# A change to a kernel

A Trainium2 kernel in raw Bass. Each change is traced through the code before it is run; then its result is given, and at the end why.

## The inputs

From the reference program:

~~~python
D_MODEL = 1024
BATCH = 1
SEQ = 256
DEPTH = 2
GRID_W = 64
CTX_LEN = 256
HEAD_DIM = 64
MIX_W = D_MODEL
Q_BLOCK = 128
ROPE_THETA = 10000.0
DIFF_HEADS = MIX_W // 2 // (2 * HEAD_DIM)
DIFF_QK = DIFF_HEADS * 2 * HEAD_DIM
DIFF_V = DIFF_HEADS * 2 * HEAD_DIM
GQA_HEADS = MIX_W // 2 // HEAD_DIM
GQA_KV_HEADS = max(1, GQA_HEADS // 4)
GQA_GROUP = GQA_HEADS // GQA_KV_HEADS
GQA_Q = GQA_HEADS * HEAD_DIM
GQA_KV_W = GQA_KV_HEADS * HEAD_DIM
AB_Q = DIFF_QK + GQA_Q
AB_KV = DIFF_QK + DIFF_V + 2 * GQA_KV_W
AB_OUT = DIFF_V + GQA_Q
WINDOW = 128
WIN_HEADS = MIX_W // 2 // HEAD_DIM
WIN_KV_HEADS = max(1, WIN_HEADS // 4)
WIN_GROUP = WIN_HEADS // WIN_KV_HEADS
WIN_Q = WIN_HEADS * HEAD_DIM
WIN_KV_W = WIN_KV_HEADS * HEAD_DIM
NA_HEADS = MIX_W // 2 // HEAD_DIM
NA_W = NA_HEADS * HEAD_DIM
NA_ROWS_MAX = 8
NA_COLS = 16
CD_Q = WIN_Q + NA_W
CD_KV = 2 * WIN_KV_W + 2 * NA_W
CD_OUT = WIN_Q + NA_W
N_GROUPS = 4
EXPERTS_PER_GROUP = 8
TOP_K_IN_GROUP = 2
MOE_BLOCK = 128
def setup_inputs(seed=0):
    out = dict(first_inputs(seed))
    for name, value in second_inputs(seed + 1).items():
        if name != "x":
            out[name + "_2"] = value
    return out
def setup_inputs(seed=0):
    import zlib
    import numpy as np
    out = dict(_drawn_inputs(seed))
    spreads = {}
    factors = {'mod_b': 5.454,
     'diff_lambda': 7.594,
     'diff_subln_g': 52.28,
     'gqa_qk_g': 63.425,
     'cd_w_out': 4.265,
     'win_sink': 40.815,
     'na_rpb': 51.881,
     'moe_b_group': 64.0,
     'moe_b_router': 54.472,
     'attn_sinks_2': 8.0}
    for name, (base, spread) in spreads.items():
        noise = np.random.default_rng([zlib.crc32(name.encode()), seed]).standard_normal(out[name].shape)
        drawn = base * np.exp(spread * noise) if base else spread * noise
        out[name] = jnp.asarray(drawn.astype(out[name].dtype))
    for name, factor in factors.items():
        out[name] = (out[name] * factor).astype(out[name].dtype)
    return out
~~~

## The kernel

This version passes the check below. Parts that the changes do not touch are left out, as marked.

~~~python
from contextlib import ExitStack
import numpy as np
import concourse.bass as bass
from concourse import mybir
ALU = mybir.AluOpType
ACT = mybir.ActivationFunctionType
AX = mybir.AxisListType
F32 = mybir.dt.float32
I32 = mybir.dt.int32
U32 = mybir.dt.uint32
P = 128
D = 1024
KC = D // P
TS = 256
HD = 64
DEPTH = 2
NE = 32
CAP = 64
# ... lines 19 to 21 left out
FFN = 2816
FC = FFN // P
ALPHA = (2.0 * DEPTH) ** 0.25
SCALE = HD ** -0.5
# ... lines 26 to 28 left out
def build_consts():
    parts, at = [], 0
    def add(name, a):
        nonlocal at
        a = np.asarray(a, np.float32).reshape(P, -1)
        CONSTS[name] = (at, a.shape[1])
        parts.append(a)
        at += a.shape[1]
    p = np.arange(P)
# ... lines 38 to 43 stand in the diff
    other = np.where(p % HD < HD // 2, p + HD // 2, p - HD // 2)
# ... lines 45 to 71 left out
def program(nc, A, out):
    stack = ExitStack()
    with stack:
# ... lines 75 to 77 left out
        def sem(name):
            if name not in sems:
                sems[name] = stack.enter_context(nc.semaphore(name))
            return sems[name]
# ... lines 82 to 91 left out
        lng = sb("lng", [P, 4, KC])
        lnb = sb("lnb", [P, 4, KC])
        lng2 = sb("lng2", [P, 4, KC])
        lnb2 = sb("lnb2", [P, 4, KC])
# ... lines 96 to 107 left out
        PS = stack.enter_context(nc.psum_tensor("PS", [P, 8, 512], F32))
# ... lines 109 to 111 left out
        def C(name):
            o, n = CONSTS[name]
            return cst[:, o:o + n]
        def CR(name, n):
            return C(name).rearrange("p (t k) -> p t k", t=n)
        ident = C("ident")
        def carve(at, *shape):
            n = int(np.prod(shape))
            v = W[:, at:at + n]
            names = "abcd"[:len(shape)]
            if len(shape) > 1:
                v = v.rearrange(f"p ({' '.join(names)}) -> p {' '.join(names)}",
                                **{names[i]: shape[i] for i in range(len(shape) - 1)})
            return v
# ... lines 126 to 167 left out
        def slot_of(seq):
            g = 0 if seq < SEG[1] else 1 if seq < SEG[2] else 2
            k = seq - SEG[g]
            return g, seq % RING, seq // RING + 1, k
        def loaded(slot):
# ... lines 173 to 179 stand in the diff
            def __init__(self, eng, name):
                self.eng, self.sem, self.n = eng, sem(name), 0
            def __call__(self, ins):
                self.n += 1
                ins.then_inc(self.sem, 1)
                self.eng.wait_ge(self.sem, self.n)
            def mark(self, ins):
                self.n += 1
                ins.then_inc(self.sem, 1)
# ... lines 189 to 192 left out
        def end_stage(eng, name):
            stage_count[name] = stage_count.get(name, 0) + 1
            eng.drain().then_inc(sem("stage_ended"), 1)
            eng.wait_ge(sem("stage_ended"), 4 * stage_count[name])
# ... lines 197 to 259 left out
        hid2 = carve(0, FC, TS)
# ... lines 261 to 313 left out
        ATT = TMP
# ... lines 315 to 361 left out
        def hv(T, c, buf=None):
            b = h if buf is None else buf
            return b[:, :, c, :] if T == 512 else b[:, 0, c, :]
        X = dict(xrow=carve(0, 4, D), xr=carve(4096, D), xT=carve(5120, KC, CAP), hid=carve(5632, 512),
                 sil=carve(6144, 512), hidT=carve(6656, 4, CAP), ysb=carve(6912, 512), LT=carve(7424, 512),
                 y1=carve(0, 4, D), y2=carve(7680, 4, D), tz=carve(11776, 2, 512))
        wgr = carve(12800, KC, CAP)
        rb = 13312
        R = {}
# ... lines 371 to 378 left out
        def proj_total(L):
            nr, np_ = sum(e["rms"] is not None for e in L), sum(e["rope"] for e in L)
            return dict(mm=len(L), evacuated=len(L), squared=nr, stat=nr, root=nr, normed=nr, rotated=np_, roped=np_)
        def att_total(s):
# ... lines 383 to 399 stand in the diff
        family = {tag: f for f, L in FAMILIES.items() for tag, _ in L}
        def sig(tag, what):
            return sem(f"{family[tag]}_{what}")
        def at(tag, what, v):
            base = 0
            for t, totals in FAMILIES[family[tag]]:
# ... lines 406 to 424 stand in the diff
                w = take(f"mod{l}")
# ... lines 426 to 434 left out
                release(sem("mod_rows"), 12 * l + j + 1)
# ... lines 436 to 449 left out
            def project(tag, L, tile_name, x, wide):
                n_rms = n_rope = 0
                w, cur = None, -1
                def stats(g):
# ... lines 454 to 472 left out
                for g, e in enumerate(L):
# ... lines 474 to 477 left out
                    for c in range(KC):
                        if e["kind"] == "f":
                            T = e["n"]
# ... lines 481 to 499 left out
            def attention(stage):
                U, cu = UNITS[stage], comp_unit[stage]
                for i in range(len(U) + 3):
# ... lines 503 to 520 left out
                    if 0 <= i - 3 < len(U):
# ... lines 522 to 526 left out
                        nk = u["n"] // P
# ... lines 528 to 537 left out
            def subln():
                for m in range(4):
                    pe.wait_ge(sem("subln_squared"), m + 1)
                    pe.matmul(PS[:, m, :], C("mean_p"), carve(m * 512, 512), start=True, stop=True)\
                      .then_inc(sem("subln_stat"), 1)
                end_stage(pe, "pe")
            def out_proj(tag, tile_name, T, x):
# ... lines 545 to 552 stand in the diff
                        release(*at(tag, "mm", g + 1))
            def front(l):
                tag, U = f"front_{l}", PAIRS[l]
                w, cur = None, -1
                def dense(g):
                    nonlocal w, cur
                    e = FRONT[g]
                    if e["tile"] != cur:
                        w, cur = take(tag), e["tile"]
# ... lines 562 to 567 stand in the diff
                        else:
                            mm = pe.matmul(PS[:, D_PS[g % 2], 0:e["n"]], h[:, 0, c, e["tt"] * P:e["tt"] * P + P],
# ... lines 570 to 575 left out
                for d in range(SLOTS):
# ... lines 577 to 600 left out
                    if d in value_at:
# ... lines 602 to 607 left out
                        for kc in range(n // P):
                            for i in range(2):
                                mm = pe.matmul(PS[HD * i:HD * i + HD, V_PS[v % 2], 0:P], u["v"][i][kc],
# ... lines 611 to 616 stand in the diff
                    if c == 0:
                        pe.wait_ge(*at(tag, "z", per_chunk(c + 7)))
                    o = PS[:, 0, 0:T].rearrange("p (s t) -> p s t", s=2) if T == 512 else PS[:, 0, 0:T]
                    mm = pe.matmul(o, C("mean_d"), hv(T, c), start=(c == 0), stop=(c == KC - 1))
                mm.then_inc(sig(tag, "mean"), 1)
                for c in range(KC):
                    pe.wait_ge(*at(tag, "squared", c + 1))
                    mm = pe.matmul(PS[:, 1, 0:T], C("mean_d"), carve(14848 + (c % 2) * 512, T),
                                   start=(c == 0), stop=(c == KC - 1))
                    mm.then_inc(sig(tag, "var"), 1)
                if last:
                    end_stage(pe, "pe")
            def moe(l):
                T = 512 if l == 0 else TS
# ... lines 631 to 642 left out
                def turn_rows(k):
                    hf, tt = divmod(k, nt)
# ... lines 645 to 671 left out
                  .then_inc(sem("orders"), 1)
# ... lines 673 to 687 left out
                with engine_loop(pe, 0, pairs) as i:
                    for s in range(2):
# ... lines 690 to 693 left out
                        b0 = pe.value_load(tab_i[0:1, bass.ds(i * 2 + s + BI + 1, 1)], min_val=0, max_val=NBLK - 1)
# ... lines 695 to 706 stand in the diff
                                mm = pe.matmul(PS[CAP:P, 2, :], X["xT"][:, c, :], w3[:, c, :],
# ... lines 708 to 727 stand in the diff
                                                   w2[:, c, h2 * 512:h2 * 512 + 512], start=(c == 0), stop=(c == 3),
                                                   skip_group_check=True)
# ... lines 730 to 736 stand in the diff
                            pe.wait_ge(*at(f"moe{l}", "z", k - 3))
# ... lines 738 to 755 stand in the diff
                tag = f"branch_{l}"
                for b, y in enumerate((ya2, cv2, yc2)):
# ... lines 758 to 771 left out
                        mm.then_inc(sig(tag, "mm"), 1)
# ... lines 773 to 779 stand in the diff
                    nm = min(4, FC - 4 * j)
                    for part, nm_ in ((0, f"ffn_gate_{l}"), (1, f"ffn_up_{l}")):
                        w = take(nm_)
                        for m in range(nm):
                            k = 4 * j + m
                            if j and part == 0:
# ... lines 786 to 811 stand in the diff
            link = Chain(act, "act_link")
            loads = [(h[:, 0], A["xT"]), (h[:, 1], A["ctxT"]),
                     (modb[:, :, :], A["mod_bT"]), (lng[:, :, :], A["ln_gT"]), (lnb[:, :, :], A["ln_bT"]),
# ... lines 815 to 907 left out
            def front(l):
# ... lines 909 to 922 left out
                for d in range(SLOTS):
# ... lines 924 to 936 left out
                    if d in score_at:
# ... lines 938 to 943 left out
                        for i in range(2):
                            p = Sm2[:, v % 2, i, 0:n]
                            ins = act.activation(p, p, ACT.Exp, bias=small[:, 8 + b + i:9 + b + i], scale=SCALE,
                                                 accum_out=small[:, 16 + b + i:17 + b + i])
                        ins.then_inc(sig(tag, "exp"), 1)
            def subln():
                for m in range(4):
                    act.activation(carve(m * 512, 512), oT[:, m, :], ACT.Square).then_inc(sem("subln_squared"), 1)
# ... lines 952 to 956 left out
            def gated(tag, l, T):
# ... lines 958 to 961 left out
                for g in range(KC):
                    act.wait_ge(*at(tag, "mm", g + 1))
# ... lines 964 to 972 stand in the diff
                    if c >= 2:
                        act.wait_ge(*at(tag, "var", c - 1))
                    o = carve(14848 + (c % 2) * 512, T)
                    if T == 512:
                        o = o.rearrange("p (s t) -> p s t", s=2)
                    act.activation(o, hv(T, c), ACT.Square).then_inc(sig(tag, "squared"), 1)
                act.wait_ge(*at(tag, "var", KC))
                act.wait_ge(*at(tag, "squared", KC))
                act.activation(carve(14848, T), PS[:, 1, 0:T], ACT.Sqrt, bias=C("eps_ln")).then_inc(sig(tag, "std"), 1)
                for c in range(KC):
                    act.wait_ge(*at(tag, "scaled", c + 1))
                    act.activation(hv(T, c), hv(T, c), ACT.Identity, scale=gain[:, c:c + 1], bias=bias[:, c:c + 1])\
                       .then_inc(sig(tag, "normed"), 1)
                if last:
                    end_stage(act, "act")
            def moe(l):
                T = 512 if l == 0 else TS
# ... lines 990 to 993 left out
                act.activation(X["LT"][:, 0:T], PS[:, 2, 0:T], ACT.Copy).then_inc(sem("logit_rows_copied"), 1)
                r1 = 0 if l == 0 else 8
                for k in range(2 * nt):
                    hf, tt = divmod(k, nt)
# ... lines 998 to 1005 left out
# ... lines 1006 to 1012 stand in the diff
                block_in()
                act.dma_start(X["xr"][0:CAP, :], Xd[CAP:2 * CAP, :]).then_inc(sem(f"xr_landed{l}"), 16)
                pairs = act.value_load(np_i[0:1, 0:1], min_val=1, max_val=NE // 2)
                with engine_loop(act, 0, pairs) as i:
                    for s in range(2):
                        n = act.value_load(tab_i[0:1, bass.ds(i * 2 + s + NI, 1)], min_val=1, max_val=8)
                        b0 = act.value_load(tab_i[0:1, bass.ds(i * 2 + s + BI + 1, 1)], min_val=0, max_val=NBLK - 1)
                        with engine_loop(act, 0, n) as k:
# ... lines 1021 to 1062 stand in the diff
                tag = f"branch_{l}"
# ... lines 1064 to 1070 stand in the diff
                    act.wait_ge(*at(tag, "mm", 8 * j + m + 1))
# ... lines 1072 to 1078 stand in the diff
        def _(dve):
# ... lines 1080 to 1085 left out
            dve.tensor_reduce(neglam[:, 1:3], carve(256, 2, HD), AX.X, ALU.add).then_inc(sem("lam_dot"), 1)
# ... lines 1087 to 1112 left out
            def modulate(l, shift, T, tag=None):
                for c in range(KC):
                    if tag:
                        dve.wait_ge(*at(tag, "normed", c + 1))
                    for s in range(T // TS):
                        ins = dve.tensor_scalar(a[:, s, c, :], h[:, s, c, :], mods[:, l, (shift + 1) * KC + c, s:s + 1],
# ... lines 1119 to 1197 left out
            def front(l):
# ... lines 1199 to 1210 left out
                for d in range(SLOTS + 1):
                    if d in score_at:
# ... lines 1213 to 1218 left out
                        for i in range(2):
                            ins = dve.scalar_tensor_tensor(out=Sm2[:, v % 2, i, 0:n], in0=u["mask"], scalar=u["slope"][i],
# ... lines 1221 to 1246 left out
            def subln():
# ... lines 1248 to 1254 left out
                end_stage(dve, "dve")
# ... lines 1256 to 1272 stand in the diff
                if T == 512:
                    o = o.rearrange("p (s t) -> p s t", s=2)
                for c in range(KC):
                    dve.tensor_tensor(hv(T, c), hv(T, c), o, ALU.subtract).then_inc(sig(tag, "centred"), 1)
                dve.wait_ge(*at(tag, "std", 1))
                link(dve.reciprocal(carve(14848, T), carve(14848, T)))
                r = carve(14848, T)
                if T == 512:
                    r = r.rearrange("p (s t) -> p s t", s=2)
                for c in range(KC):
                    dve.tensor_tensor(hv(T, c), hv(T, c), r, ALU.mult).then_inc(sig(tag, "scaled"), 1)
            def moe(l):
                T = 512 if l == 0 else TS
# ... lines 1286 to 1301 left out
                for t in range(nt):
                    ins = dve.tensor_tensor(R["em"][:, t, :].rearrange("p (g e) -> p g e", g=4),
# ... lines 1304 to 1306 left out
                for t in range(nt):
                    ins = dve.max(R["emx"][:, t, :], R["em"][:, t, :])
                link(ins)
                for t in range(nt):
                    ins = dve.max_index(eidx[:, t, :], R["emx"][:, t, :], R["em"][:, t, :])
# ... lines 1312 to 1335 left out
                dve.wait_ge(sem("orders"), l + 1)
# ... lines 1337 to 1350 left out
                SL = PS[:, 1, 0:NE * nt].rearrange("p (t e) -> p t e", e=NE)
                for k in range(2):
                    ins = dve.tensor_tensor(R["tmp"][:, k, 0:nt, :], A2[:, k], SL, ALU.mult)
                link(ins)
                for k in range(2):
                    ins = dve.tensor_reduce(R["dd"][:, k, 0:nt], R["tmp"][:, k, 0:nt, :], AX.X, ALU.add)
# ... lines 1357 to 1368 left out
                with engine_loop(dve, 0, pairs) as i:
                    for s in range(2):
                        n = dve.value_load(tab_i[0:1, bass.ds(i * 2 + s + NI, 1)], min_val=1, max_val=8)
                        b0 = dve.value_load(tab_i[0:1, bass.ds(i * 2 + s + BI + 1, 1)], min_val=0, max_val=NBLK - 1)
# ... lines 1373 to 1395 stand in the diff
                        hh = h[:, s, 4 * hf:4 * hf + 4, (tt % 2) * P:(tt % 2) * P + P]
                        gate = mods[:, l, 5 * KC + 4 * hf:5 * KC + 4 * hf + 4, s:s + 1]
                        link(dve.tensor_tensor(tz, ps, gate.to_broadcast([P, 4, P]), ALU.mult))
                        dve.scalar_tensor_tensor(out=hh, in0=hh, scalar=ALPHA, in1=tz, op0=ALU.mult, op1=ALU.add)\
                           .then_inc(sig(f"moe{l}", "z"), 1)
# ... lines 1401 to 1403 left out
                end_stage(dve, "dve")
            project("proj0", PROJ[0])
            end_stage(dve, "dve")
# ... lines 1407 to 1413 stand in the diff
# ... lines 1414 to 1416 left out
                                         in1=CR("nbhd", 2), op0=ALU.mult, op1=ALU.add)
# ... lines 1418 to 1424 stand in the diff
                front(l)
                tag = f"branch_{l}"
                for b in range(3):
                    dve.wait_ge(*at(tag, "gates", b + 1))
                    for m in range(KC):
# ... lines 1430 to 1433 left out
                        else:
                            link(dve.tensor_tensor(mt2[:, m % 2, :], G2[b][:, m, :], PS[:, m, 0:TS], ALU.mult))
# ... lines 1436 to 1443 stand in the diff
                    nm = min(4, FC - 4 * j)
# ... lines 1445 to 1456 stand in the diff
            def idle(n):
                for _ in range(n):
                    end_stage(pool, "pool")
            def moe(l):
                T = 512 if l == 0 else TS
                nt = T // P
                pool.sem_inc(sem(f"y_stored{l}"), 32)
                pool.sem_inc(sem(f"y_copied{l}"), 1)
                pool.sem_inc(sem(f"w13_done{l}"), 1)
                pool.sem_inc(sem(f"w2_done{l}"), 1)
                pool.wait_ge(sem("dest"), l + 1)
                pool.wait_ge(sem("rows_copied"), 8 if l == 0 else 12)
                for tt in range(nt):
# ... lines 1470 to 1483 stand in the diff
            pool.memset(zeros, 0.0).then_inc(sem("zero_rows"), 1)
            pool.wait_ge(sem("zero_rows"), 1)
            for b in range(13):
                pool.dma_start(Xd[b * 256:b * 256 + 256, :].rearrange("(p r) n -> p r n", p=P),
                               zeros.unsqueeze(1).to_broadcast([P, 2, D])).then_inc(sem("blocks_zeroed"), 16)
            for b in range(NBLK * CAP // 256):
                pool.dma_start(Yd[b * 256:b * 256 + 256, :].rearrange("(p r) n -> p r n", p=P),
                               zeros.unsqueeze(1).to_broadcast([P, 2, D])).then_inc(sem("outs_zeroed"), 16)
            pool.wait_ge(sem("blocks_zeroed"), 16 * 13)
# ... lines 1493 to 1499 stand in the diff
                g, slot, n, k = slot_of(seq)
                name, view, src = tiles[seq]
# ... lines 1502 to 1584 left out
~~~

## The check

Each version is built for the chip and then run in the instruction-level simulator with its race detector on. The run must end, and the outputs must be finite and agree with the reference within bounds. A version can fail by a data race, a semaphore race, a deadlock, NaN or inf, wrong values, a read of memory that it has not written, or a refusal by the build. The simulator fills memory that was never written with NaN and refuses most reads of bytes that still belong to an earlier tile.

## Change 1, to the kernel above

~~~diff
--- before.py
+++ after.py
@@ -38,6 +38,7 @@
     add("ident", np.eye(P))
     add("ones", np.ones((P, P)))
     add("mean_d", np.full((P, P), 1.0 / D))
+    add("minus_mean_d", np.full((P, P), -1.0 / D))
     add("mean_p", np.full((P, P), 1.0 / P))
     add("mean_h", (p[:, None] // HD == p[None, :] // HD) / HD)
     add("before", p[:, None] < p[None, :])
@@ -173,7 +174,7 @@
             return sem(f"tile_loaded_{slot}")
         def moe_loaded(l, slot):
             return sem(f"expert_tile_loaded_{l}_{slot}")
-        used = []
+        used = {}
         def engine_loop(eng, start, end):
             return nc.Fori(start, end, engines=[eng.engine], hint_back_edge=True)
         class Chain:
@@ -383,17 +384,17 @@
             u, j = len(UNITS[s]), len(comp_unit[s])
             return dict(scores=j, max=j, exp=j, probs=u, transposed=u, turned=u, pv=u, out=u)
         NORM = dict(mean=1, squared=KC, var=KC, std=1, centred=KC, scaled=KC, normed=KC)
-        MIX = dict(NORM, mm=KC, gated=KC, z=KC)
+        LN = dict(mm=KC, gated=0, z=KC, squared=KC, summed=KC - 1, squares=KC - 2, stats=2, roots=2, var=1,
+                  near=2, centred=KC - 2, scaled=KC, normed=KC)
         FAMILIES = {
             "projection": [("proj0", proj_total(PROJ[0])), ("proj1", proj_total(PROJ[1]))],
             "attention": [(s, att_total(s)) for s in ("att0", "att1")],
             "front": [(f"front_{l}", dict(mm=len(FRONT), evacuated=len(FRONT), doubled=1, scores=NP_, shifted=NP_, masked=NP_,
                                           exp=NP_, probs=NP_, turned=NP_, weights=NP_, pv=NP_, out=NP_, convolved=4))
                       for l in range(DEPTH)],
-            "norm": [("mix0", MIX), ("moe0", dict(NORM, mm=0, gated=0, z=8)), ("mix1", MIX),
-                     ("moe1", dict(NORM, mm=0, gated=0, z=4)),
-                     ("mix2_0", dict(MIX, gated=0)), ("down_0", dict(NORM, mm=0, gated=0, z=KC)),
-                     ("mix2_1", dict(MIX, gated=0)), ("down_1", dict(NORM, mm=0, gated=0, z=KC))],
+            "norm": [("moe0", dict(NORM, z=8)), ("moe1", dict(NORM, z=4))],
+            "layernorm": [("mix0", dict(LN, gated=KC)), ("mix1", dict(LN, gated=KC))] +
+                         [(f"{s}_{l}", LN) for l in range(DEPTH) for s in ("mix2", "down")],
             "branch": [(f"branch_{l}", dict(mm=24, gates=3, merged=24)) for l in range(DEPTH)],
             "ffn": [(f"ffn_{l}", dict(mm=2 * FC, silu=FC, hid=FC)) for l in range(DEPTH)],
         }
@@ -406,19 +407,29 @@
                 if t == tag:
                     return sig(tag, what), base + v
                 base += totals[what]
+        LN_ORDER = {s: (6, 7, 0, 1, 2, 3, 4, 5) if s[0] == "d" else tuple(range(KC)) for s in
+                    ("mix0", "mix1", "mix2_0", "mix2_1", "down_0", "down_1")}
+        LN_T = {s: 512 if s == "mix0" else TS for s in LN_ORDER}
+        def ln_bufs(tag):
+            T, b = LN_T[tag], 4096 if tag in ("mix0", "mix1") else 11776
+            return {k: carve(b + i * T, T) for i, k in enumerate(("sum6", "sum7", "sq6", "msq", "std"))}
+        def ln_square(tag, p):
+            return carve(14848 + (p % 2) * 512, LN_T[tag])
+        def wide(ap, T):
+            return ap.rearrange("p (s t) -> p s t", s=2) if T == 512 else ap
         @block.tensor
         def _(pe):
-            taken = [0]
+            taken, held = [0], []
             def take(name):
                 seq = taken[0]
                 assert tiles[seq][0] == name, (tiles[seq][0], name)
-                assert len(used) == seq
+                held.append(seq)
                 g, slot, n, _ = slot_of(seq)
                 pe.wait_ge(loaded(slot), 16 * n)
                 taken[0] += 1
                 return tiles[seq][1](ring[:, slot, :])
-            def release(s, v):
-                used.append((s, v))
+            def release(s, v, newest=False):
+                used[held.pop(-1 if newest else 0)] = (s, v)
             pe.wait_ge(sem("cc_cleared"), 1)
             pe.wait_ge(sem("silu_c"), 1)
             def modulation_rows(l, j):
@@ -545,8 +556,10 @@
                 for g in range(KC):
                     if g % 4 == 0:
                         w = take(tile_name)
+                    if g >= 6:
+                        pe.wait_ge(*at(tag, "z", g - 5))
                     for c in range(KC):
-                        mm = pe.matmul(PS[:, g, 0:T], w[:, c, (g % 4) * P:(g % 4) * P + P], x[:, c, 0:T],
+                        mm = pe.matmul(PS[:, g % 6, 0:T], w[:, c, (g % 4) * P:(g % 4) * P + P], x[:, c, 0:T],
                                        start=(c == 0), stop=(c == KC - 1))
                     mm.then_inc(sig(tag, "mm"), 1)
                     if g % 4 == 3:
@@ -562,6 +575,8 @@
                     if g >= 2:
                         pe.wait_ge(*at(tag, "evacuated", g - 1))
                     for c in range(KC):
+                        if g == 0 and l:
+                            pe.wait_ge(*at(f"down_{l - 1}", "normed", c + 1))
                         if e["kind"] == "f":
                             mm = pe.matmul(PS[:, D_PS[g % 2], 0:TS], w[:, c, e["c0"]:e["c0"] + P], h[:, 0, c, :],
                                            start=(c == 0), stop=(c == KC - 1))
@@ -611,6 +626,22 @@
                                                PT2[:, v % 2, i * n + kc * P:i * n + kc * P + P],
                                                start=(kc == 0), stop=(kc == n // P - 1), skip_group_check=True)
                         mm.then_inc(sig(tag, "pv"), 1)
+            def layernorm(tag):
+                T, B, last = LN_T[tag], ln_bufs(tag), LN_ORDER[tag][-1]
+                mean, square = PS[:, 6, 0:T], PS[:, 7, 0:T]
+                pe.wait_ge(*at(tag, "summed", KC - 2))
+                pe.matmul(mean, C("mean_d"), B["sum6"], start=True, stop=False)
+                pe.wait_ge(*at(tag, "squares", KC - 2))
+                pe.matmul(square, C("mean_d"), B["sq6"], start=True, stop=False)
+                pe.wait_ge(*at(tag, "z", KC))
+                pe.matmul(wide(mean, T), C("mean_d"), hv(T, last), start=False, stop=True).then_inc(sig(tag, "stats"), 1)
+                pe.wait_ge(*at(tag, "squared", KC))
+                pe.matmul(square, C("mean_d"), ln_square(tag, KC - 1), start=False, stop=True).then_inc(sig(tag, "stats"), 1)
+                pe.wait_ge(*at(tag, "summed", KC - 1))
+                for c in range(2, KC):
+                    o = PS[:, c - 2, 0:T]
+                    pe.matmul(wide(o, T), ident, hv(T, c), start=True, stop=False)
+                    pe.matmul(o, C("minus_mean_d"), B["sum7"], start=False, stop=True).then_inc(sig(tag, "centred"), 1)
             def norm(tag, T, per_chunk, last=True):
                 for c in range(KC):
                     pe.wait_ge(*at(tag, "z", per_chunk(c)))
@@ -695,12 +726,12 @@
                         loads = pe.snap(i * 16 + 16)
                         for q in (0, 1):
                             pe.wait_ge(moe_loaded(l, (r0 + 3 * s + q) % RING), loads)
-                            pe.sem_inc(sem("pe_step"), 1)
+                            pe.sem_inc(sem("engine_step"), 1)
                         with engine_loop(pe, 0, n) as k:
                             j1 = pe.snap(b0 + k + 1)
                             landed = pe.snap((b0 + k + 2) * 16)
                             pe.wait_ge(sem(f"x_ready{l}"), j1)
-                            pe.sem_inc(sem("pe_step"), 1)
+                            pe.sem_inc(sem("engine_step"), 1)
                             for c in range(KC):
                                 pe.matmul(PS[0:CAP, 2, :], X["xT"][:, c, :], w1[:, c, :], start=(c == 0), stop=(c == KC - 1),
                                           skip_group_check=True)
@@ -708,20 +739,20 @@
                                                start=(c == 0), stop=(c == KC - 1), skip_group_check=True)
                             mm.then_inc(sem(f"w13_done{l}"), 1)
                             pe.wait_ge(sem(f"xr_landed{l}"), landed)
-                            pe.sem_inc(sem("pe_step"), 1)
+                            pe.sem_inc(sem("engine_step"), 1)
                             turn_block()
                             pe.wait_ge(sem(f"hidden{l}"), j1)
-                            pe.sem_inc(sem("pe_step"), 1)
+                            pe.sem_inc(sem("engine_step"), 1)
                             for c in range(4):
                                 mm = pe.transpose(PS[:, 4, c * CAP:c * CAP + CAP], X["hid"][0:CAP, c * P:c * P + P],
                                                   ident[0:CAP, 0:CAP])
                             mm.then_inc(sem(f"hidden_turned{l}"), 1)
                             pe.wait_ge(moe_loaded(l, (r0 + 3 * s + 2) % RING), loads)
-                            pe.sem_inc(sem("pe_step"), 1)
+                            pe.sem_inc(sem("engine_step"), 1)
                             pe.wait_ge(sem(f"y_copied{l}"), j1)
-                            pe.sem_inc(sem("pe_step"), 1)
+                            pe.sem_inc(sem("engine_step"), 1)
                             pe.wait_ge(sem(f"hidden_ready{l}"), j1)
-                            pe.sem_inc(sem("pe_step"), 1)
+                            pe.sem_inc(sem("engine_step"), 1)
                             for c in range(4):
                                 for h2 in range(2):
                                     mm = pe.matmul(PS[h2 * CAP:h2 * CAP + CAP, 6, :], X["hidT"][:, c, :],
@@ -730,7 +761,7 @@
                             mm.then_inc(sem(f"w2_done{l}"), 1)
                 end_stage(pe, "pe")
                 for tt in range(nt):
-                    pe.wait_ge(sem(f"mixed{l}"), tt + 1)
+                    pe.wait_ge(sem("mixed"), 4 * l + tt + 1)
                     for hf in range(2):
                         k = 2 * tt + hf
                         if k >= 4:
@@ -738,18 +769,18 @@
                         for c in range(4):
                             mm = pe.transpose(PS[:, 2 + k % 4, c * P:c * P + P],
                                               X["y1"][:, tt, (4 * hf + c) * P:(4 * hf + c) * P + P], ident)
-                        mm.then_inc(sem(f"moe{l}_back"), 1)
+                        mm.then_inc(sem("moe_back"), 1)
                 norm(f"moe{l}", T, lambda c: 2 * nt)
             project("proj0", PROJ[0], "in0", a, True)
             attention("att0")
             subln()
             out_proj("mix0", "out0", 512, oT)
-            norm("mix0", 512, lambda c: KC, last=False)
+            layernorm("mix0")
             moe(0)
             project("proj1", PROJ[1], "in1", a, True)
             attention("att1")
             out_proj("mix1", "out1", TS, o1T)
-            norm("mix1", TS, lambda c: KC, last=False)
+            layernorm("mix1")
             moe(1)
             for l in range(DEPTH):
                 front(l)
@@ -773,7 +804,7 @@
                     release(*at(tag, "mm", b * KC + KC))
                 pe.wait_ge(*at(tag, "merged", 3 * KC))
                 out_proj(f"mix2_{l}", f"out2_{l}", TS, M2)
-                norm(f"mix2_{l}", TS, lambda c: KC)
+                layernorm(f"mix2_{l}")
                 tag = f"ffn_{l}"
                 g = 0
                 for j in range(6):
@@ -786,26 +817,37 @@
                                 pe.wait_ge(*at(tag, "silu", k - 3))
                             if j and part == 1:
                                 pe.wait_ge(*at(tag, "hid", k - 3))
+                            if g == 0:
+                                pe.wait_ge(*at(f"mix2_{l}", "scaled", 3))
                             for c in range(KC):
+                                if g == 0:
+                                    pe.wait_ge(*at(f"mix2_{l}", "normed", c + 1))
                                 mm = pe.matmul(PS[:, 4 * part + m, 0:TS], w[:, c, m * P:m * P + P], h[:, 0, c, :],
                                                start=(c == 0), stop=(c == KC - 1))
                             mm.then_inc(sig(tag, "mm"), 1)
                             g += 1
                         release(*at(tag, "mm", g))
-                for j in range(6):
-                    nk = min(4, FC - 4 * j)
+                for j in range(4):
                     w = take(f"ffn_down_{l}")
-                    for c in range(nk):
+                    for c in range(4):
                         if j == 0 and c == 0:
                             pe.wait_ge(*at(tag, "hid", FC - 2))
                         for m in (2, 3, 6, 7, 0, 1, 4, 5):
                             if j == 0 and c == 0 and m == 0:
                                 pe.wait_ge(*at(tag, "hid", FC))
                             mm = pe.matmul(PS[:, m, 0:TS], w[:, c, m * P:m * P + P], hid2[:, 4 * j + c, :],
-                                           start=(j == 0 and c == 0), stop=(4 * j + c == FC - 1))
-                    mm.then_inc(sem(f"down_{l}"), 1)
-                    release(sem(f"down_{l}"), j + 1)
-                norm(f"down_{l}", TS, lambda c: KC)
+                                           start=(j == 0 and c == 0), stop=False)
+                    mm.then_inc(sem("down_tile"), 1)
+                    release(sem("down_tile"), 4 * l + j + 1)
+                ends = [take(f"ffn_down_{l}"), take(f"ffn_down_{l}")]
+                for m in LN_ORDER[f"down_{l}"]:
+                    for k in range(16, FC):
+                        mm = pe.matmul(PS[:, m, 0:TS], ends[k // 20][:, k % 4, m * P:m * P + P], hid2[:, k, :],
+                                       start=False, stop=(k == FC - 1))
+                    mm.then_inc(sig(f"down_{l}", "mm"), 1)
+                for j in (4, 5):
+                    release(*at(f"down_{l}", "mm", KC))
+                layernorm(f"down_{l}")
             assert taken[0] == len(tiles)
         @block.scalar
         def _(act):
@@ -964,9 +1006,30 @@
                     if g >= 2:
                         act.wait_ge(*at(tag, "z", g - 1))
                     for s in range(T // TS):
-                        ins = act.activation(carve(13824 + (g % 2) * 512 + s * TS, TS), PS[:, g, s * TS:s * TS + TS],
+                        ins = act.activation(carve(13824 + (g % 2) * 512 + s * TS, TS), PS[:, g % 6, s * TS:s * TS + TS],
                                              ACT.Copy, scale=mods[:, l, 2 * KC + g, s:s + 1])
                     ins.then_inc(sig(tag, "gated"), 1)
+                    if g:
+                        ln_squared(tag, g - 1)
+            def ln_squared(tag, p):
+                T = LN_T[tag]
+                act.wait_ge(*at(tag, "z", p + 1))
+                if p >= 2:
+                    act.wait_ge(*at(tag, "squares", max(1, p - 2)))
+                act.activation(wide(ln_square(tag, p), T), hv(T, LN_ORDER[tag][p]), ACT.Square)\
+                   .then_inc(sig(tag, "squared"), 1)
+            def layernorm(tag, gain, bias):
+                T, B = LN_T[tag], ln_bufs(tag)
+                for p in range(KC - 1 if tag in ("mix0", "mix1") else 0, KC):
+                    ln_squared(tag, p)
+                act.wait_ge(*at(tag, "stats", 1))
+                act.activation(B["msq"], PS[:, 6, 0:T], ACT.Square).then_inc(sig(tag, "roots"), 1)
+                act.wait_ge(*at(tag, "var", 1))
+                act.activation(B["std"], B["msq"], ACT.Sqrt, bias=C("eps_ln")).then_inc(sig(tag, "roots"), 1)
+                for c in range(KC):
+                    act.wait_ge(*at(tag, "scaled", c + 1))
+                    act.activation(hv(T, c), hv(T, c), ACT.Identity, scale=gain[:, c:c + 1], bias=bias[:, c:c + 1])\
+                       .then_inc(sig(tag, "normed"), 1)
             def norm(tag, T, gain, bias, last=True):
                 for c in range(KC):
                     act.wait_ge(*at(tag, "centred", c + 1))
@@ -1006,7 +1069,7 @@
                 def block_in():
                     act.activation(X["xT"], PS[:, 0, :].rearrange("p (c t) -> p c t", c=KC), ACT.Copy)\
                        .then_inc(sem(f"x_ready{l}"), 1)
-                act.wait_ge(sem(f"x_scattered{l}"), 32 * nt)
+                act.wait_ge(sem("x_scattered"), 128 if l == 0 else 192)
                 act.dma_start(X["xr"][0:CAP, :], Xd[0:CAP, :]).then_inc(sem(f"xr_landed{l}"), 16)
                 act.wait_ge(sem("outs_zeroed"), 16 * (NBLK * CAP // 256))
                 act.wait_ge(sem(f"x_turned{l}"), 1)
@@ -1021,42 +1084,42 @@
                             j2 = act.snap(b0 + k + 2)
                             stored = act.snap((b0 + k + 1) * 32)
                             act.wait_ge(sem(f"w13_done{l}"), j2)
-                            act.sem_inc(sem("act_step"), 1)
+                            act.sem_inc(sem("engine_step"), 1)
                             act.activation(X["sil"][CAP:P, :], PS[0:CAP, 2, :], ACT.Silu).then_inc(sem(f"silu{l}"), 1)
                             act.wait_ge(sem(f"x_turned{l}"), j2)
-                            act.sem_inc(sem("act_step"), 1)
+                            act.sem_inc(sem("engine_step"), 1)
                             block_in()
                             act.dma_start(X["xr"][0:CAP, :], Xd[bass.ds(b0 * CAP + k * CAP + 2 * CAP, CAP), :])\
                                .then_inc(sem(f"xr_landed{l}"), 16)
                             act.wait_ge(sem(f"y_stored{l}"), stored)
-                            act.sem_inc(sem("act_step"), 1)
+                            act.sem_inc(sem("engine_step"), 1)
                             act.wait_ge(sem(f"w2_done{l}"), j2)
-                            act.sem_inc(sem("act_step"), 1)
+                            act.sem_inc(sem("engine_step"), 1)
                             act.activation(X["ysb"], PS[:, 6, :], ACT.Copy).then_inc(sem(f"y_copied{l}"), 1)
                             act.wait_ge(sem(f"y_copied{l}"), j2)
-                            act.sem_inc(sem("act_step"), 1)
+                            act.sem_inc(sem("engine_step"), 1)
                             for h2 in range(2):
                                 act.dma_start(Yd[bass.ds(b0 * CAP + k * CAP, CAP), h2 * 512:h2 * 512 + 512],
                                               X["ysb"][h2 * CAP:h2 * CAP + CAP, :]).then_inc(sem(f"y_stored{l}"), 16)
                 final = act.value_load(tab_i[0:1, bass.ds(pairs * 2 + BI, 1)], min_val=0, max_val=NBLK - 1)
                 extent = act.value_load(tab_i[0:1, bass.ds(pairs * 2 - 1, 1)], min_val=1, max_val=8)
                 act.wait_ge(sem(f"y_stored{l}"), act.snap((final + extent + 1) * 32))
-                act.sem_inc(sem("act_step"), 1)
+                act.sem_inc(sem("engine_step"), 1)
                 act.sem_inc(sem("y_all"), 1)
                 act.wait_ge(sem(f"xr_landed{l}"), act.snap((final + extent + 2) * 16))
-                act.sem_inc(sem("act_step"), 1)
+                act.sem_inc(sem("engine_step"), 1)
                 end_stage(act, "act")
                 norm(f"moe{l}", T, lng[:, 2 * l + 1, :], lnb[:, 2 * l + 1, :])
             project("proj0", PROJ[0], (kraw, kT[:, 4:6, :], 512))
             attention("att0")
             subln()
             gated("mix0", 0, 512)
-            norm("mix0", 512, lng[:, 0, :], lnb[:, 0, :], last=False)
+            layernorm("mix0", lng[:, 0, :], lnb[:, 0, :])
             moe(0)
             project("proj1", PROJ[1], (kraw, kT[:, 4:6, :], 512), rpb=True)
             attention("att1")
             gated("mix1", 1, TS)
-            norm("mix1", TS, lng[:, 2, :], lnb[:, 2, :], last=False)
+            layernorm("mix1", lng[:, 2, :], lnb[:, 2, :])
             moe(1)
             for l in range(DEPTH):
                 front(l)
@@ -1064,7 +1127,7 @@
                 act.wait_ge(*at(f"front_{l}", "evacuated", len(FRONT)))
                 for b in range(3):
                     act.activation(G2[b], G2[b], ACT.Sigmoid).then_inc(sig(tag, "gates"), 1)
-                norm(f"mix2_{l}", TS, lng2[:, 2 * l, :], lnb2[:, 2 * l, :])
+                layernorm(f"mix2_{l}", lng2[:, 2 * l, :], lnb2[:, 2 * l, :])
                 tag = f"ffn_{l}"
                 for k in range(FC):
                     j, m = divmod(k, 4)
@@ -1072,7 +1135,8 @@
                     if k >= 4:
                         act.wait_ge(*at(tag, "hid", k - 3))
                     act.activation(sg2[:, m, :], PS[:, m, 0:TS], ACT.Silu).then_inc(sig(tag, "silu"), 1)
-                norm(f"down_{l}", TS, lng2[:, 2 * l + 1, :], lnb2[:, 2 * l + 1, :])
+                layernorm(f"down_{l}", lng2[:, 2 * l + 1, :], lnb2[:, 2 * l + 1, :])
+            act.wait_ge(*at(f"down_{DEPTH - 1}", "normed", KC))
             act.dma_start(out, h[:, 0]).then_inc(sem("out_stored"), 16)
             act.wait_ge(sem("out_stored"), 16)
         @block.vector
@@ -1256,17 +1320,50 @@
             def residual(tag, T, gated):
                 if gated:
                     dve.memset(wgr[:, :, 36:CAP], 0.0).then_inc(sem("router_cleared"), 1)
-                for g in range(KC):
+                B = ln_bufs(tag)
+                for p, g in enumerate(LN_ORDER[tag]):
                     if gated:
                         dve.wait_ge(*at(tag, "gated", g + 1))
                         o = carve(13824 + (g % 2) * 512, T)
                     else:
-                        dve.wait_ge(*at(tag, "mm", g + 1))
-                        o = PS[:, g, 0:T]
-                    if T == 512:
-                        o = o.rearrange("p (s t) -> p s t", s=2)
-                    dve.scalar_tensor_tensor(out=hv(T, g), in0=hv(T, g), scalar=ALPHA, in1=o, op0=ALU.mult, op1=ALU.add)\
+                        dve.wait_ge(*at(tag, "mm", p + 1))
+                        o = PS[:, g if tag[0] == "d" else g % 6, 0:T]
+                    dve.scalar_tensor_tensor(out=hv(T, g), in0=hv(T, g), scalar=ALPHA, in1=wide(o, T), op0=ALU.mult, op1=ALU.add)\
                        .then_inc(sig(tag, "z"), 1)
+                    if not p:
+                        continue
+                    dve.wait_ge(*at(tag, "z", p + 1))
+                    if p > 1:
+                        dve.wait_ge(*at(tag, "summed", p - 1))
+                    before = hv(T, LN_ORDER[tag][0]) if p == 1 else wide(B["sum6"], T)
+                    dve.tensor_tensor(wide(B["sum7" if p == KC - 1 else "sum6"], T), before, hv(T, g), ALU.add)\
+                       .then_inc(sig(tag, "summed"), 1)
+                    if p < KC - 1:
+                        dve.wait_ge(*at(tag, "squared", p + 1))
+                        if p > 1:
+                            dve.wait_ge(*at(tag, "squares", p - 1))
+                        dve.tensor_tensor(B["sq6"], ln_square(tag, 0) if p == 1 else B["sq6"], ln_square(tag, p), ALU.add)\
+                           .then_inc(sig(tag, "squares"), 1)
+            def layernorm(tag):
+                T, B = LN_T[tag], ln_bufs(tag)
+                def near(c):
+                    dve.tensor_tensor(hv(T, c), hv(T, c), wide(PS[:, 6, 0:T], T), ALU.subtract).then_inc(sig(tag, "near"), 1)
+                dve.wait_ge(*at(tag, "stats", 1))
+                near(0)
+                dve.wait_ge(*at(tag, "stats", 2))
+                dve.wait_ge(*at(tag, "roots", 1))
+                dve.tensor_tensor(B["msq"], PS[:, 7, 0:T], B["msq"], ALU.subtract).then_inc(sig(tag, "var"), 1)
+                near(1)
+                dve.wait_ge(*at(tag, "roots", 2))
+                link(dve.reciprocal(B["std"], B["std"]))
+                for c in range(KC):
+                    if c < 2:
+                        dve.wait_ge(*at(tag, "near", c + 1))
+                        x = hv(T, c)
+                    else:
+                        dve.wait_ge(*at(tag, "centred", c - 1))
+                        x = wide(PS[:, c - 2, 0:T], T)
+                    dve.tensor_tensor(hv(T, c), x, wide(B["std"], T), ALU.mult).then_inc(sig(tag, "scaled"), 1)
             def norm(tag, T):
                 dve.wait_ge(*at(tag, "mean", 1))
                 o = PS[:, 0, 0:T]
@@ -1373,23 +1470,23 @@
                         with engine_loop(dve, 0, n) as k:
                             j1 = dve.snap(b0 + k + 1)
                             dve.wait_ge(sem(f"silu{l}"), j1)
-                            dve.sem_inc(sem("dve_step"), 1)
+                            dve.sem_inc(sem("engine_step"), 1)
                             dve.tensor_tensor(X["hid"][0:CAP, :], X["sil"][CAP:P, :], PS[CAP:P, 2, :], ALU.mult)\
                                .then_inc(sem(f"hidden{l}"), 1)
                             dve.wait_ge(sem(f"hidden_turned{l}"), j1)
-                            dve.sem_inc(sem("dve_step"), 1)
+                            dve.sem_inc(sem("engine_step"), 1)
                             dve.tensor_copy(X["hidT"], PS[:, 4, 0:4 * CAP].rearrange("p (c t) -> p c t", c=4))\
                                .then_inc(sem(f"hidden_ready{l}"), 1)
                 end_stage(dve, "dve")
                 for tt in range(nt):
                     b = tt
-                    dve.wait_ge(sem(f"y_gathered{l}_{tt}"), 32)
+                    dve.wait_ge(sem(f"y_gathered_{tt}"), 32 * (l + 1))
                     link(dve.tensor_scalar(X["y1"][:, b, :], X["y1"][:, b, :], w12[:, 0, tt:tt + 1], None, ALU.mult))
                     dve.scalar_tensor_tensor(out=X["y1"][:, b, :], in0=X["y2"][:, b, :], scalar=w12[:, 1, tt:tt + 1],
-                                             in1=X["y1"][:, b, :], op0=ALU.mult, op1=ALU.add).then_inc(sem(f"mixed{l}"), 1)
+                                             in1=X["y1"][:, b, :], op0=ALU.mult, op1=ALU.add).then_inc(sem("mixed"), 1)
                     for hf in range(2):
                         k = 2 * tt + hf
-                        dve.wait_ge(sem(f"moe{l}_back"), k + 1)
+                        dve.wait_ge(sem("moe_back"), 8 * l + k + 1)
                         ps = PS[:, 2 + k % 4, :].rearrange("p (c t) -> p c t", c=4)
                         tz = X["tz"][:, k % 2, :].rearrange("p (c t) -> p c t", c=4)
                         s = tt // 2
@@ -1407,7 +1504,7 @@
             attention("att0")
             subln()
             residual("mix0", 512, True)
-            norm("mix0", 512)
+            layernorm("mix0")
             modulate(0, 3, 512, "mix0")
             moe(0)
             project("proj1", PROJ[1])
@@ -1418,7 +1515,7 @@
             end_stage(dve, "dve")
             attention("att1")
             residual("mix1", TS, True)
-            norm("mix1", TS)
+            layernorm("mix1")
             modulate(1, 3, TS, "mix1")
             moe(1)
             for l in range(DEPTH):
@@ -1436,8 +1533,7 @@
                             dve.tensor_tensor(M2[:, m, :], M2[:, m, :], mt2[:, m % 2, :], ALU.add)\
                                .then_inc(sig(tag, "merged"), 1)
                 residual(f"mix2_{l}", TS, False)
-                norm(f"mix2_{l}", TS)
-                end_stage(dve, "dve")
+                layernorm(f"mix2_{l}")
                 tag = f"ffn_{l}"
                 for k in range(FC):
                     j, m = divmod(k, 4)
@@ -1445,12 +1541,8 @@
                     dve.wait_ge(*at(tag, "silu", k + 1))
                     dve.wait_ge(*at(tag, "mm", 8 * j + nm + m + 1))
                     dve.tensor_tensor(hid2[:, k, :], sg2[:, m, :], PS[:, 4 + m, 0:TS], ALU.mult).then_inc(sig(tag, "hid"), 1)
-                dve.wait_ge(sem(f"down_{l}"), 6)
-                for g in range(KC):
-                    dve.scalar_tensor_tensor(out=h[:, 0, g, :], in0=h[:, 0, g, :], scalar=ALPHA, in1=PS[:, g, 0:TS],
-                                             op0=ALU.mult, op1=ALU.add).then_inc(sig(f"down_{l}", "z"), 1)
-                norm(f"down_{l}", TS)
-                end_stage(dve, "dve")
+                residual(f"down_{l}", TS, False)
+                layernorm(f"down_{l}")
         @block.gpsimd
         def _(pool):
             link = Chain(pool, "pool_link")
@@ -1470,14 +1562,14 @@
                     for k in range(2):
                         pool.indirect_dma_start(out=Xd[0:NBLK * CAP, :],
                                                 out_offset=bass.IndirectOffsetOnAxis(ap=dest_i[:, k, tt:tt + 1], axis=0),
-                                                in_=X["xrow"][:, tt, :], in_offset=None).then_inc(sem(f"x_scattered{l}"), 16)
+                                                in_=X["xrow"][:, tt, :], in_offset=None).then_inc(sem("x_scattered"), 16)
                 end_stage(pool, "pool")
                 pool.wait_ge(sem("y_all"), l + 1)
                 for tt in range(nt):
                     for k, y in enumerate((X["y1"], X["y2"])):
                         pool.indirect_dma_start(out=y[:, tt, :], out_offset=None, in_=Yd[0:NBLK * CAP, :],
                                                 in_offset=bass.IndirectOffsetOnAxis(ap=dest_i[:, k, tt:tt + 1], axis=0))\
-                            .then_inc(sem(f"y_gathered{l}_{tt}"), 16)
+                            .then_inc(sem(f"y_gathered_{tt}"), 16)
                 end_stage(pool, "pool")
             idle(4)
             zeros = carve(11776, D)
@@ -1493,7 +1585,6 @@
             moe(0)
             idle(2)
             moe(1)
-            idle(2 * 2)
         @block.sync
         def _(sp):
             def load(seq):
~~~

### Trace

1. Diff in order.
   - Constants: `minus_mean_d` is added (128 columns of -1/1024).
   - `used` becomes a dict keyed by sequence number, with a `held` list.
   - Families: `norm` keeps moe0 and moe1. A new `layernorm` family has six tags and 13 counters.
   - Helpers: `LN_ORDER`, `LN_T`, `ln_bufs` (W at 4096 or 11776), `ln_square`, `wide`.
   - PE: `out_proj` uses bank g % 6. `front` waits for `normed` of the previous down. A new `layernorm` uses banks 6 and 7 for statistics and 0..5 for centred values. `*_step` becomes `engine_step`. `mixed` and `moe_back` are shared by both layers. The FFN waits change, and the down projection is split 4 tiles + 2.
   - ACT: `ln_squared`, `layernorm`, `x_scattered` shared, final wait on `normed`.
   - DVE: `residual` with running sums, `layernorm`, `y_gathered_{tt}` shared, end_stages removed.
   - Pool: shared counters, `idle(2 * 2)` removed.

2. Tile bookkeeping. The old assert `len(used) == seq` held at each take, so each tile was released before the next take, and `held.pop(0)` pops that tile. The one new overlap is `ends`, with two tiles held. The loop `for j in (4, 5)` pops them oldest first, each with mm 8. Indices: k=16..19 gives `ends[0]` chunks 0..3, and k=20,21 gives `ends[1]` chunks 0,1. FC=22 ends there. The ring covers `r0 + 3 * s + 2`, so two slots exist.

3. Shared semaphores.
   - `x_scattered`: layer 0 adds 4·32=128, layer 1 adds 2·32, total 192. The waits are 128 and 192.
   - `y_gathered_0`: 32, then 64.
   - `mixed`: 4 in layer 0, then waits 5,6.
   - `moe_back`: 8, then 9..12.
   - `down_tile`: 1..4, then 5..8.
   - Layer 1 increments follow the layer 0 stages, and no wait can be met early. `engine_step` has three incrementers but no printed wait.

4. Semaphore supply. Thirteen layernorm names come in. Norm mm and gated go (2), steps lose 2, down 1, scattered 1, gathered 2, mixed 1, back 1, ten in all. The net is +3. The full list is left out.

5. `out_proj` banks. g=6 reuses bank 0 after z 1, and g=7 bank 1 after z 2. In the gated case z 1 follows gated 1, the ACT read of bank 0. Otherwise z itself is the read. Both uses close.

6. Can `residual` and ACT deadlock? In mix0 at p=1, DVE waits squared 2. ACT issues that in iteration g=2, after gated 3, which needed z 1 and mm 3. `ln_squared(1)` needs z 2, already incremented. At p=6, squared 7 comes at g=7, needing mm 8, which needs z 2. At p=7 no square is awaited, and ACT issues squared 8 in `layernorm`. For mix2 and down, ACT runs all p in `layernorm`. Progress holds.

7. Square buffers. p=2 overwrites buffer 0 after squares 1, the add that read p=0 and p=1. p=3 takes buffer 1 after squares 1. p=4 waits 2 (read of p=2), and p=7 waits 5 (read of p=5). The RAW waits on DVE are z p+1, summed p-1 and squares p-1, so same-engine pipelining is covered.

8. Statistics. summed is incremented at p=1..7 (7 = KC-1), squares at p=1..6 (6 = KC-2). PE takes sum6 at summed 6 and adds hv(last) after z 8. For down, the order (6,7,0..5) frees banks 6 and 7 by p=1, before the mean matmul, and last is 5. Each statistics group starts in its own bank, so no start clears the other's written bits. Variance is E[z²] − mean² with eps in Sqrt, the same value as before algebraically.

9. Centred values. After summed 7, PE writes z_c + (−mean) into bank c−2. `minus_mean_d` times sum7 holds all eight chunks. All z reads of banks 0..5 are done by then. DVE's c=2 waits centred 1, c=7 waits 6. The overwrite of hv(c) follows PE's read. Chunks 0 and 1 use `near`: does near(0) overwrite something ACT is still squaring? DVE already waited squared 7, and position 7 is chunk 7 or 5, not 0. That question closes.

10. Does bank 6 have two readers? After stats 1, ACT runs `act.activation(B["msq"], PS[:, 6, 0:T], ACT.Square)` and DVE runs near(0), which also reads PS[:,6]. Nothing orders these two. The Trainium skill's PSUM page says a ScalarE read and a VectorE read in one bank × quadrant collide on silicon. No write to bank 6 is in flight, so the bytes are not in dispute. Whether the simulator reports read against read is not shown, so this stays an open risk. near(1) comes after roots 1 and is ordered.

11. msq, var and std. The var subtract waits stats 2 and roots 1, Sqrt waits var 1, reciprocal waits roots 2 and is linked. All are single-writer chains. The subtract and the scaled products have at most one PSUM input each, which is legal.

12. Removed end_stages. PE, ACT, DVE and pool each lose four (mix2 and down, two layers), so the 4·count waits still match.
    - FFN: bank 0 is written after `scaled` 3, the read of bank 0 by c=2. The first group then waits normed 8, which covers banks 1..7.
    - hid2 is written after ffn mm, by which time PE has read M2.
    - The final DMA waits normed 8.

13. Front of layer 1. PE's first group waits only normed 1 before writing `D_PS[g % 2]`. DVE may still be reading banks 0..5 for c≥2, while banks 6 and 7 are finished before scaled 1. D_PS is left out. With 6/7 this is safe, with 0..5 it races. DVE and ACT front preambles are also left out.

14. W regions. In mix0 the buffers span 4096..6656, clear of xrow (0..4096) and of wgr (12800). The xr DMA waits x_scattered, after DVE's routing. In down, 11776..13056 is clear of hid2 (0..5632) and of 14848. The places of oT, o1T, M2 and G2 are left out.

15. Moe entry. PE's moe reads modulated chunks, and DVE issues modulate after all scaled reads of banks 0..5. The exact waits are left out, but `modulate` itself waits normed.

16. Weighing: every printed count and producer line matches. The riskiest new accesses are the unordered reads of bank 6 and the front bank of layer 1. The first involves no write; the second rests on an unseen constant, with near(1) ahead of scaled 1 closing it for banks 6 and 7. The forecast is a pass, with a bank conflict or race as the main alternative.

Verdict before the run: it passes the check (chance of passing: 62 in 100).

### Result

The version failed with a data race.

~~~text
PsumBankConflict: PSUM bank conflict (core 0): Activation READ(PS) and the earlier DVE READ(PS) both use PSUM bank 6, partitions 0-31, and nothing orders them: the earlier instruction is DVE instruction #418 and engine Activation is only synchronized with DVE instructions through #416.
Prior Instruction I-9081 : DVE TensorTensor wait:S[layernorm_stats]>=1 out=[dt.float32@h_set:[[4096, 128], [2048, 2], [1, 256]]] in=[dt.float32@h_set:[[4096, 128], [2048, 2], [1, 256]], dt.float32@PS_set+3072:[[4096, 128], [1, 512]]] op=AluOpType.subtract  update:S[layernorm_near]++1
Current Instruction I-6453 : ACT Activation wait:S[layernorm_stats]>=1 out=[dt.float32@W_set+5632:[[15872, 128], [1, 512]]] in=[dt.float32@PS_set+3072:[[4096, 128], [1, 512]], 0, 1, 0] func=ActivationFunctionType.Square  update:S[layernorm_roots]++1
~~~

## Trying a fix

Step 10 found this fault: PS+3072 is bank 6, ACT I-6453 squares it into W+5632 (`msq` of mix0), and DVE I-9081 is `near(0)`; both wait only for `layernorm_stats` 1. A repair must order the two reads. DVE's existing `roots` 1 wait does so if it precedes `near(0)`.

~~~diff
--- before.py
+++ after.py
@@ -1350,7 +1350,7 @@
                     dve.tensor_tensor(hv(T, c), hv(T, c), wide(PS[:, 6, 0:T], T), ALU.subtract).then_inc(sig(tag, "near"), 1)
                 dve.wait_ge(*at(tag, "stats", 1))
+                dve.wait_ge(*at(tag, "roots", 1))
                 near(0)
                 dve.wait_ge(*at(tag, "stats", 2))
-                dve.wait_ge(*at(tag, "roots", 1))
                 dve.tensor_tensor(B["msq"], PS[:, 7, 0:T], B["msq"], ALU.subtract).then_inc(sig(tag, "var"), 1)
                 near(1)
~~~

`roots` 1 is posted by the ACT instruction that reads bank 6, so both `near` reads now follow it, in all six layernorms. No count changes. No cycle arises: that Square needs `stats` 1, whose inputs DVE finished in `residual`. The failure was in mix0, the first layernorm, so a later fault may have been hidden; the layer 1 `front` and its unseen `D_PS` banks are the main doubt. Chance of passing: 77 in 100.

The patched version passed the check.

The pass confirms that `roots` 1 orders DVE's `near(0)` after ACT's Square in all six layernorms; the patched version was not run on a chip. It cures the fault by moving a wait that DVE already had, and `near(0)` no longer runs beside that Square or beside the square of the last chunk, which ACT issues before it. An order is not the only possible repair, since reads of different banks need none. The kept `stats` 1 wait is redundant, since `roots` 1 implies it. The doubt about `D_PS` rests on left-out lines, and the pass shows no conflict there.

## Why change 1 failed

The deciding rule, from the PSUM page of the Trainium skill and the message, is that two engines' accesses to one bank and quadrant need an order, even when both are reads. Before the change, `norm` kept the engines apart: DVE read the mean from bank 0, and ACT read the variance from bank 1.

A chip is exposed to harm too: that page reports measured ScalarE-read with VectorE-read collisions that end in status 1004 and mostly return wrong data.

The trace in hindsight. Step 10 found the exact pair and wrote "Nothing orders these two", then left it as "an open risk". It argued that "No write to bank 6 is in flight, so the bytes are not in dispute". The premise holds; the conclusion does not, since colliding reads mostly return wrong data without any write. The step cited the page's collision rule but not that consequence. The check runs with a race detector on and fails a version for a data race, so an unordered same-bank pair with no closing line should have decided the forecast. Step 16 leaned on the same argument with "The first involves no write", which is true in itself, and let matching counts outweigh the unordered pair. Step 11's "All are single-writer chains" holds for the counters but not for the buffers: ACT and then DVE write `msq` and `std`, in an order that the waits give.

The other counts recheck: net +3 semaphores, four stages removed per engine, and `x_scattered` 128 and 192.

To carry over. When a change lets two of TensorE, ScalarE and VectorE run with no order between them, for example by starting on one matmul's completion count, check whether both touch the same PSUM bank and quadrant. Two reads there need an order between them just as a read and a write do, whichever columns they touch.
